# A change to a kernel

A Trainium2 kernel in raw Bass. Each change is traced through the code before it is run; then its result is given, and at the end why.

## The inputs

From the reference program:

~~~python
D_MODEL = 2048
BATCH = 1
SEQ = 256
DEPTH = 1
MEM_LEN = 256
EPS = 1e-6
GN_EPS = 1e-5
ROPE_THETA = 10000.0
HEAD_DIM = 64
ATT_Q_HEADS = 16
ATT_KV_HEADS = 2
ATT_WIDTH = ATT_Q_HEADS * HEAD_DIM
WINDOW = 128
BLOCK = 128
RET_HEADS = 4
RET_HEAD_DIM = 256
RET_WIDTH = RET_HEADS * RET_HEAD_DIM
RET_CHUNK = 128
MIX_WIDTH = ATT_WIDTH + RET_WIDTH
ATT_KV_WIDTH = ATT_KV_HEADS * HEAD_DIM
IN_COLS = ATT_WIDTH + 2 * ATT_KV_WIDTH + 4 * RET_WIDTH
XATT_HEADS = 4
XATT_HEAD_DIM = 128
XATT_WIDTH = XATT_HEADS * XATT_HEAD_DIM
PEER_HEADS = 8
PEER_N_KEYS = 128
PEER_N_EXPERTS = PEER_N_KEYS * PEER_N_KEYS
PEER_QUERY_DIM = 256
PEER_HALF_DIM = PEER_QUERY_DIM // 2
PEER_TOPK = 16
PEER_TOKEN_BLOCK = 128
kernel_name = "hymba_swa_retnet_peer_hybrid"
_drawn_inputs = setup_inputs
def setup_inputs(seed: int = 0) -> dict:
    key = jax.random.key(seed)
    ks = jax.random.split(key, 24)
    nrm = jax.random.normal
    f32 = jnp.float32
    def gain(k, n):
        return 1.0 + 0.02 * nrm(k, (DEPTH, n), f32)
    x = nrm(ks[0], (BATCH, SEQ, D_MODEL), f32)
    mem = nrm(ks[1], (BATCH, MEM_LEN, D_MODEL), f32)
    offsets = jax.random.randint(ks[2], (BATCH, 1), 0, 4096, dtype=jnp.int32)
    positions = offsets + jnp.arange(SEQ, dtype=jnp.int32)[None, :]
    return {
        "x": x,
        "mem": mem,
        "positions": positions,
        "mix_norm_gain": gain(ks[3], D_MODEL),
        "w_in": nrm(ks[4], (DEPTH, D_MODEL, IN_COLS), f32) * D_MODEL ** -0.5,
        "att_sinks": nrm(ks[5], (DEPTH, ATT_Q_HEADS), f32),
        "att_out_gain": gain(ks[6], ATT_WIDTH),
        "ret_out_gain": gain(ks[7], RET_WIDTH),
        "w_out": nrm(ks[8], (DEPTH, MIX_WIDTH, D_MODEL), f32) * MIX_WIDTH ** -0.5,
        "cross_norm_gain": gain(ks[9], D_MODEL),
        "mem_norm_gain": gain(ks[10], D_MODEL),
        "w_xq": nrm(ks[11], (DEPTH, D_MODEL, XATT_WIDTH), f32) * D_MODEL ** -0.5,
        "w_xk": nrm(ks[12], (DEPTH, D_MODEL, XATT_WIDTH), f32) * D_MODEL ** -0.5,
        "w_xv": nrm(ks[13], (DEPTH, D_MODEL, XATT_WIDTH), f32) * D_MODEL ** -0.5,
        "w_xo": nrm(ks[14], (DEPTH, XATT_WIDTH, D_MODEL), f32) * XATT_WIDTH ** -0.5,
        "ffn_norm_gain": gain(ks[15], D_MODEL),
        "w_peer_q": nrm(ks[16], (DEPTH, D_MODEL, PEER_HEADS * PEER_QUERY_DIM), f32) * D_MODEL ** -0.5,
        "peer_sub_keys": nrm(ks[17], (DEPTH, PEER_HEADS, 2, PEER_N_KEYS, PEER_HALF_DIM), f32) * PEER_HALF_DIM ** -0.5,
        "peer_u": nrm(ks[18], (DEPTH, PEER_N_EXPERTS, D_MODEL), f32) * D_MODEL ** -0.5,
        "peer_v": nrm(ks[19], (DEPTH, PEER_N_EXPERTS, D_MODEL), f32) * (PEER_HEADS * PEER_TOPK) ** -0.5,
        "final_norm_gain": 1.0 + 0.02 * nrm(ks[20], (D_MODEL,), f32),
    }
def setup_inputs(seed=0):
    import zlib
    import numpy as np
    out = dict(_drawn_inputs(seed))
    spreads = {}
    factors = {'att_sinks': 8.0,
     'att_out_gain': 4.74,
     'ret_out_gain': 8.0,
     'cross_norm_gain': 8.0,
     'mem_norm_gain': 8.0,
     'ffn_norm_gain': 52.975,
     'final_norm_gain': 8.286}
    for name, (base, spread) in spreads.items():
        noise = np.random.default_rng([zlib.crc32(name.encode()), seed]).standard_normal(out[name].shape)
        drawn = base * np.exp(spread * noise) if base else spread * noise
        out[name] = __import__('jax').numpy.asarray(drawn.astype(out[name].dtype))
    for name, factor in factors.items():
        out[name] = (out[name] * factor).astype(out[name].dtype)
    return out
~~~

## The kernel

This version passes the check below. Parts that the changes do not touch are left out, as marked.

~~~python
from contextlib import ExitStack
import concourse.bass as bass
from concourse import mybir
F32 = mybir.dt.float32
F32R = mybir.dt.float32r
BF16 = mybir.dt.bfloat16
I32 = mybir.dt.int32
U32 = mybir.dt.uint32
ALU = mybir.AluOpType
ACT = mybir.ActivationFunctionType
AX = mybir.AxisListType.X
P = 128
T = 256
TB = T // P
D = 2048
DC = D // P
EPS = 1e-6
GN_EPS = 1e-5
HD, QH, KVH = 64, 16, 2
RH, RD = 4, 256
XH, XD = 4, 128
PH, NK, TOPK = 8, 128, 16
HP = 2 * PH
# ... lines 24 to 26 left out
PW = 1024
RAW = 4
SPL = 3
BODY = 12
IN_TILES = [(0, 512), (512, 512), (1024, 256)] + [(QR + 512 * n, 512) for n in range(8)]
# ... lines 32 to 40 left out
V0 = U0 + 2 * NK
END = V0 + 2 * NK
# ... lines 43 to 52 left out
CHUNKS_PER_BODY = BODY // 2
C_TABLES, C_GATE = 48, 54
# ... lines 55 to 64 stand in the diff
H_AT = 0
# ... lines 66 to 68 left out
GN_AT = Y_AT + TB * D
QAT_AT = GN_AT + D
KT_AT = QAT_AT + 8 * T
P_AT = KT_AT + 2 * T
# ... lines 73 to 87 left out
IDENT_AT = BIG - P
IOTA_AT = IDENT_AT - P
GAIN_AT = IOTA_AT - 6 * DC
# ... lines 91 to 108 left out
S_AT = SK_AT + HP * P
assert ZL_AT + DC * T <= QPT_AT and ZH_AT >= QXT_AT + XH * T and TMP_AT + DC * T <= ZH_AT
TK_AT = S_AT + TB * HP * P
# ... lines 112 to 128 left out
def hymba_layer(nc, x, mem, x_t, mem_t, pos, gain_cols, gain_rows, w_front, w_u, w_v, sub_keys, sinks,
                ident_d, iota_d, mask_d, decay_d, zeta_d, xi_d, inv_d, u_rows, sparse_d, x2_dram, out, out_rows):
    ctx = ExitStack()
    with ctx:
        def sb(name, shape, dt=F32):
            return ctx.enter_context(nc.sbuf_tensor(name, shape, dt))
        def sem(name):
            return ctx.enter_context(nc.semaphore(name))
        in_big = ExitStack()
        in_big.enter_context(nc.sbuf_tensor("below_z", [P, ZH_AT], F32))
        zh = in_big.enter_context(nc.sbuf_tensor("zh", [P, DC, T], F32R))
# ... lines 140 to 143 left out
        whi = sb("whi", [P, SPL, PW], F32R)
        wlo = sb("wlo", [P, SPL, PW], F32R)
        iota = sb("iota", [P, P], BF16)
        stats = sb("stats", [P, 240])
        of_u = ExitStack()
        i2_table = of_u.enter_context(nc.sbuf_tensor("i2_table", [P, T], F32))
        hot2_rows = of_u.enter_context(nc.sbuf_tensor("hot2_rows", [P, 2, 2, 2, P], F32R))
# ... lines 151 to 164 stand in the diff
        x2_inverse = ps[:, 2, 0:T]
        parts_table = ps[:, 6, :].rearrange("p (a b) -> p a b", a=2)
        def at(off, *dims):
            n = 1
            for d in dims:
                n *= d
            v = big[:, off:off + n]
            if len(dims) == 2:
                v = v.rearrange("p (a b) -> p a b", a=dims[0])
            if len(dims) == 3:
                v = v.rearrange("p (a b c) -> p a b c", a=dims[0], b=dims[1])
            if len(dims) == 4:
                v = v.rearrange("p (a b c d) -> p a b c d", a=dims[0], b=dims[1], c=dims[2])
            return v
        ident = at(IDENT_AT, P)
        IOTA_F32 = at(IOTA_AT, P)
        H = at(H_AT, TB, IN_COLS)
# ... lines 182 to 208 left out
        GAIN = at(GAIN_AT, 6, DC)
# ... lines 210 to 223 left out
        S = at(S_AT, TB * PH, 2 * NK)
        W = at(0, NK, TD)
# ... lines 226 to 228 left out
        PICK_GATE, PICK_R = at(PICK_AT + 2 * P, P), at(PICK_AT + 3 * P, 1)
# ... lines 230 to 240 stand in the diff
        hi_done = sem("hi_done")
        lo_done = sem("lo_done")
        lo_v_done = sem("lo_v_done")
        used = sem("used")
        ident_in, gain_in = sem("ident_in"), sem("gain_in")
        xr_in = [sem(f"xr_in{i}") for i in range(TB)]
        x_in, mem_in = [sem(f"x_in{i}") for i in range(TB)], [sem(f"mem_in{i}") for i in range(TB)]
# ... lines 248 to 258 stand in the diff
        squares, var_ready, root_ready = sem("squares"), sem("var_ready"), sem("root_ready")
# ... lines 260 to 275 left out
                                                          sem("gates_ready"), sem("table_T"))
# ... lines 277 to 285 stand in the diff
            if first_count in (A_MEM, A_MEM2):
# ... lines 287 to 292 left out
        def _(sp):
            def load(n0, j, source, split=lo_done):
                sp.wait_ge(split, n0 + (j - RAW + 1))
                sp.dma_start(raw[:, j % RAW, :], source).then_inc(raw_in[j % RAW], 16)
            for j in range(RAW):
                sp.dma_start(raw[:, j, :], w_front[j]).then_inc(raw_in[j], 16)
# ... lines 299 to 304 left out
            for j in range(RAW, BODY):
                load(0, j, w_front[j])
                if j - RAW < len(constants):
                    dst, src, arrived = constants[j - RAW]
                    sp.dma_start(dst, src).then_inc(arrived, 16)
# ... lines 310 to 315 left out
            rest = 2 * NK // BODY * BODY
            for j in range(rest, 2 * NK):
                load(U0, j, w_u[j])
            for j in range(BODY):
                load(V0, j, w_v[j])
            with sp.Fori(1, 2 * NK // BODY) as i:
                for j in range(BODY):
                    load(i * BODY + (V0 - POOL_END), j, w_v[i * BODY + j], lo_v_done)
            for j in range(rest, 2 * NK):
# ... lines 325 to 333 stand in the diff
            def rest_of(n0, j):
                pool.wait_ge(hi_done, n0 + (j + 1))
                nc.gpsimd.tensor_tensor(wlo[:, j % SPL, :], raw[:, j % RAW, :], whi[:, j % SPL, :],
                                        ALU.subtract).then_inc(lo_done, 1)
# ... lines 338 to 359 stand in the diff
            act.dma_start(GAIN, gain_cols.rearrange("p (a b) -> p a b", a=6)).then_inc(gain_in, 16)
            for q in range(4):
                act.dma_start(XT[:, 4 * q:4 * q + 4, :], x_t[:, 4 * q:4 * q + 4, :]).then_inc(xT_in[q], 16)
            def load_rows(k):
                tb, cols = k // 2, slice(k % 2 * 1024, (k % 2 + 1) * 1024)
                act.dma_start(Y[:, tb, cols], x[0, tb * P:(tb + 1) * P, cols]).then_inc(x_in[tb], 16)
            def load_memory_rows(k):
                tb, cols = k // 2, slice(k % 2 * 1024, (k % 2 + 1) * 1024)
                act.dma_start(at(MEM_AT, TB, D)[:, tb, cols], mem[0, tb * P:(tb + 1) * P, cols]).then_inc(mem_in[tb], 16)
            def load_ident(_):
                act.dma_start(ident, ident_d).then_inc(ident_in, 16)
            def square_sum(src, col, unread):
                steps[0] += 1
                nc.scalar.activation(unread, src, ACT.Square, accum_out=stats[:, SS + col:SS + col + 1]).then_inc(squares, 1)
                act.wait_ge(squares, steps[0])
            def root(n, var, to, cols):
                act.wait_ge(var_ready, n)
                nc.scalar.activation(stats[:, to:to + cols], stats[:, var:var + cols], ACT.Sqrt).then_inc(root_ready, 1)
            def high(j, n0=0):
                act.wait_ge(raw_in[j % RAW], (n0 + (j // RAW * RAW + RAW)) * (16 // RAW))
                if not (isinstance(n0, int) and n0 + j < SPL):
                    act.wait_ge(used, n0 + (j - SPL + 1))
                nc.scalar.activation(whi[:, j % SPL, :], raw[:, j % RAW, :], ACT.Copy).then_inc(hi_done, 1)
            def split_high(v, b):
# ... lines 384 to 392 left out
                to = zh if v == A_X2 else xh
# ... lines 394 to 507 left out
            with act.Fori(C_GATE // CHUNKS_PER_BODY, NK // CHUNKS_PER_BODY) as i:
                for j in range(BODY):
                    high(j, i * BODY + U0)
                    if j % 2 == 1:
                        gelu_in_place(i * CHUNKS_PER_BODY - ACT_BANKS, j // 2 - 2 + ACT_BANKS)
            for j in range(NK // CHUNKS_PER_BODY * BODY, 2 * NK):
# ... lines 514 to 516 left out
            def high_v(n0, j):
# ... lines 518 to 525 stand in the diff
            act.wait_ge(gated, TOK_PAIRS)
            gated_high(0, 0)
            gated_high(0, 1)
            high_v(0, 1)
# ... lines 530 to 542 stand in the diff
                        act.dma_start(X_S[part, :], x2_dram[TD:T, cols]).then_inc(x_s_in, 16)
                    if j == 6:
# ... lines 545 to 587 stand in the diff
        def _(dve):
            n = [0]
            def step(ins):
                n[0] += 1
                ins.then_inc(dve_step, 1)
                dve.wait_ge(dve_step, n[0])
            def inverse_root(count, var, rt, to, cols, ready=None, scratch=None):
                v, t, r = stats[:, var:var + cols], stats[:, rt:rt + cols], stats[:, to:to + cols]
                dve.wait_ge(root_ready, count)
# ... lines 597 to 599 left out
                if scratch is not None:
# ... lines 601 to 607 left out
                    else:
                        ins.then_inc(ready, 1)
# ... lines 610 to 691 left out
            def in_tile(t):
                c0, w = IN_TILES[t]
# ... lines 694 to 701 left out
                if t == 2:
                    def twice(tb, k, x, other, op):
                        to = at(P_AT + tb * KVH * P, KVH, 2, HD)[:, :, :, k * HD // 2:(k + 1) * HD // 2]
# ... lines 705 to 707 left out
                elif t < 7:
                    half, tab = (HD // 2, 0) if t < 2 else (RD // 2, 32)
                    def in_place(tb, k, x, other, op):
                        to = H[:, tb, c0:c0 + w].rearrange("p (n two f) -> p n two f", two=2, f=half)
# ... lines 712 to 828 left out
            def out_tile(first, t, pieces, banks, other):
                dve.wait_ge(used, first + pieces * (t + 1))
                cols = slice(512 * t, 512 * t + 512)
# ... lines 832 to 1018 left out
            nc.vector.tensor_tensor(GE, GE, top1.unsqueeze(2).broadcast_to([P, 16, TOPK]), ALU.mult).then_inc(gates_ready, 1)
# ... lines 1020 to 1025 left out
            rest = at(TK_AT + T, T)
            high = hot2_rows[:, 0].rearrange("p a b c -> p (a b c)")[:, 0:T]
            step(nc.vector.tensor_copy(rest, ps[:, 5, 0:T]))
            step(nc.vector.tensor_copy(high, rest))
            nc.vector.tensor_copy(parts_table[:, 0, :], high)
            step(nc.vector.tensor_tensor(parts_table[:, 1, :], rest, high, ALU.subtract))
# ... lines 1032 to 1038 stand in the diff
            for k in range(2):
                ins = nc.vector.tensor_scalar(IDX[k].bitcast(I32), IDX[k], ROW_OF[:, k:k + 1], None, ALU.add)
            ins.then_inc(picks, 1)
            assert c == C_TABLES and C_ONES - c == 4
# ... lines 1043 to 1061 left out
            def take_chunk(k0, c, pairs):
                dve.wait_ge(gelu_done, k0 + (c + 1 - C_ONES))
# ... lines 1064 to 1066 left out
            def gate_step(i, j, last=None):
# ... lines 1068 to 1077 left out
                nc.vector.reduce_sum(gates, ps[:, 4 + q % 2, :].rearrange("p (m h k) -> p m k h", m=2, h=2), AX).then_inc(joined_parts, 1)
                if j % 2 == 0:
                    take_chunk(i * CHUNKS_PER_BODY + (C_GATE - CHUNKS_PER_BODY), j // 2 - 2 + CHUNKS_PER_BODY, g)
                dve.wait_ge(act_taken, i * CHUNKS_PER_BODY + (C_ONES + 1 + j // 2))
# ... lines 1082 to 1100 left out
            joins_done = C_GATE + full * CHUNKS_PER_BODY + left // 2
            takes_done = joins_done - 2
            def v_step(j, split=True):
                if split:
# ... lines 1105 to 1125 stand in the diff
                    return
                if slot > 1:
                    dve.wait_ge(rows_taken, P + slot - 1)
                acc = X_GAINED if slot % 2 else X_S
                nc.vector.scalar_tensor_tensor(acc, row, weight, acc, ALU.mult, ALU.add).then_inc(rows_taken, 1)
            for k in range(takes_done, NK - 1):
                take_chunk(0, k, TOK_PAIRS)
# ... lines 1133 to 1158 stand in the diff
                    assert done[1] == P
                    dve.wait_ge(rows_taken, 2 * P)
                    step(nc.vector.tensor_tensor(X_S, X_S, X_GAINED, ALU.add))
# ... lines 1162 to 1183 stand in the diff
            step(nc.vector.reciprocal(LAST_R, LAST_ROOT))
# ... lines 1185 to 1197 stand in the diff
                for ready, count in counts:
                    pe.wait_ge(ready, count)
# ... lines 1200 to 1209 left out
            def rows_piece(n, c0, width, last_chunk, banks, at_chunk=0, half_done=None):
                pe.wait_ge(lo_done, n + 1)
                s = n % SPL
                for tb in range(TB):
                    for c in range(PW // width):
                        m = c0 + c
                        t = slice(tb * P, (tb + 1) * P)
                        cols = slice(c * width, (c + 1) * width)
# ... lines 1218 to 1221 left out
                ins.then_inc(used, 1)
            def cols_piece(n, c0, last_chunk, banks, hi=xh, lo=xl):
                pe.wait_ge(lo_done, n + 1)
                s = n % SPL
                for c in range(2):
                    for b in range(4):
                        m = c0 + c
                        cols = slice(c * 512 + b * P, c * 512 + (b + 1) * P)
# ... lines 1230 to 1264 left out
            def p_transposes(b):
# ... lines 1266 to 1270 left out
                for m in range(8):
                    at_row = m * P // w * (w + 1) + m * P % w
# ... lines 1273 to 1443 left out
            def u_piece(i, j):
# ... lines 1445 to 1448 left out
                for c in range(8):
                    m = j % 2 * 8 + c
                    cols = slice(c * P, (c + 1) * P)
                    sums = ps[:, j // 2 % ACT_BANKS, :]
                    nc.tensor.matmul(sums[:, 0:2 * TD], whi[:, s, cols], x_parts[:, :, m, 0:TD], start=m == 0, stop=False,
                                     skip_group_check=True)
                    ins = nc.tensor.matmul(sums[:, TD:2 * TD], wlo[:, s, cols], xh[:, m, 0:TD], start=False, stop=m == DC - 1,
                                           skip_group_check=True)
# ... lines 1457 to 1490 left out
            last = slice(P, 2 * P)
# ... lines 1492 to 1498 left out
            first = C_GATE // CHUNKS_PER_BODY
# ... lines 1500 to 1510 left out
            for j in range(BODY):
                u_piece(first + full, j)
                if j < left:
                    gate_products(full, j)
# ... lines 1515 to 1562 stand in the diff
                    for b in range(2):
                        ins = nc.tensor.matmul(ps[:, b, 2 * TD:512], FOLD, SUMS[:, b * 64:(b + 1) * 64],
                                               start=False, stop=False, skip_group_check=True)
# ... lines 1566 to 1591 stand in the diff
TILE_END = []
for _c, _w in IN_TILES:
    TILE_END.append((TILE_END[-1] if TILE_END else W_IN) + DC * _w // PW)
# ... lines 1595 to 1681 left out
def kernel(**inputs):
# ... lines 1683 to 1689 left out
    front = [_pieces(w_in[:, c:c + w], w) for c, w in IN_TILES]
# ... lines 1691 to 1697 stand in the diff
    decay = np.where(diff[None] >= 0, np.exp(np.maximum(diff, 0)[None] * lg[:, None, None]), 0.0) * RD ** -0.5
# ... lines 1699 to 1703 left out
    by_chunk = [g.reshape(DC, P).T for g in (a["mix_norm_gain"][0], a["mem_norm_gain"][0],
                                             np.concatenate([a["att_out_gain"][0], a["ret_out_gain"][0]]),
# ... lines 1706 to 1712 stand in the diff
        "pos": a["positions"].astype(np.int32).reshape(TB, P).T,
        "gains": np.concatenate(by_chunk, 1), "gain_rows": np.stack([a["ffn_norm_gain"][0], a["final_norm_gain"]]),
        "w_front": np.concatenate(front), "w_u": u, "w_v": v,
        "sub_keys": a["peer_sub_keys"][0].reshape(HP, NK, P).transpose(2, 0, 1).reshape(P, HP * NK),
        "sinks": a["att_sinks"].reshape(1, QH),
# ... lines 1718 to 1728 left out
    x2_dram = nc.dram_tensor("x2_scratch", (T, D), F32, kind="Internal").ap()
# ... lines 1730 to 1736 left out
~~~

## The check

Each version is built for the chip and then run in the instruction-level simulator with its race detector on. The run must end, and the outputs must be finite and agree with the reference within bounds. A version can fail by a data race, a semaphore race, a deadlock, NaN or inf, wrong values, a read of memory that it has not written, or a refusal by the build. The simulator fills memory that was never written with NaN and refuses most reads of bytes that still belong to an earlier tile.

## Change 1, to the kernel above

~~~diff
--- before.py
+++ after.py
@@ -55,10 +55,19 @@
 C_ONES = C_GATE - 2
 TD, TS, PARTS, PD = 224, 32, 4, 512
 TOK_PAIRS = TD // 2
-GROUPS = P // 4
+RING_U, RING_V = 16, 12
 ACT_BANKS = 3
 POOL_END = V0 + 8
 FOLD_BODY, LAST_ROWS = 10, 242
+OPENING, SPARE_BLOCKS = 8, 5
+def issued_u(d):
+    return OPENING + d // 2 if d < 12 else 26 + (d - 12) // 2 if d < 16 else 28 + (d - 16) * 3 // 4
+def taken_u(d):
+    return 14 + d * 3 // 4 if d < 12 else 31 + (d - 12) * 3 // 4
+def issued_v(e):
+    return 118 + e * 3 // 4 if e < 8 else 135 + (e - 8) // 2 if e < 12 else 137 + (e - 12) * 21 // 25
+def taken_v(e):
+    return 132 + e * 4 // 5 if e < 8 else 140 + (e - 8) * 21 // 25
 PAIRS_PER_BODY = 10
 assert POOL_END == V0 + BODY - RAW and POOL_END % BODY == 0 and CHUNKS_PER_BODY % ACT_BANKS == 0
 BIG = NK * T
@@ -151,14 +160,13 @@
         of_u.enter_context(nc.sbuf_tensor("hot_skew", [P, 16], F32))
         hot1_row = of_u.enter_context(nc.sbuf_tensor("hot1_row", [P, 2, P], F32R))
         of_u.close()
-        gate_hi = sb("gate_hi", [P, 2, T], F32R)
-        gate_lo = sb("gate_lo", [P, 2, T], F32R)
-        sb("rest_of_gates", [P, 576])
+        gate_parts = sb("gate_parts", [P, SPL, 2, TD], F32R)
+        sb("rest_of_gates", [P, 256])
         first = ExitStack()
         x_parts = first.enter_context(nc.sbuf_tensor("x_parts", [P, 2, DC, T], F32R))
         xh, xl = x_parts[:, 0], x_parts[:, 1]
         first.close()
-        x2_back = sb("x2_back", [P, TB, D])
+        x2_back = sb("x2_back", [P, 2, TB, PW])
         gather_low = sb("gather_low", [P, 2, 4, PD])
         ps = ctx.enter_context(nc.psum_tensor("ps", [P, 8, 512], F32))
         i1_table = ps[:, 3, 0:T]
@@ -230,11 +238,14 @@
         SUMS, WEIGHTS = at(PICK_AT, P), at(PICK_AT + P, P)
         IDX = [at(IDX_AT + k * P, P) for k in range(2)]
         X_S, X_GAINED, GAIN_S, LAST_GAIN_S = (at(TK_AT + k * PD, PD) for k in range(4))
-        GATHERED = [gather_low[:, 0], gather_low[:, 1]] + [x2_back[:, k, :].rearrange("p (a b) -> p a b", a=4) for k in range(2)]
+        RING = [gather_low[:, 0], gather_low[:, 1]] + [x2_back[:, k].rearrange("p a (b c) -> p (a b) c", c=PD) for k in (1, 0)]
+        ROW = [RING[k // 4][:, k % 4, :] for k in range(RING_U)]
+        FIRST = x2_back[:, 0].rearrange("p a b -> p (a b)")[:, 0:8 * TD].rearrange("p (a b) -> p a b", a=8)
+        SUM_SQ, ONE_SQ = (at(TK_AT + 4 * PD + k * TD, TD) for k in range(2))
         LATE = at(TK_AT + PD, ACT_BANKS, TD)
         v_rows = w_v.rearrange("k p (h w) -> (k p h) w", h=2)
         SQ, OUT = at(0, DC, TD), at(DC * TD, DC, TD)
-        COPY = at(2 * DC * TD, 4, 2 * TD)
+        SECOND = at(2 * DC * TD, 8, TD)
         LAST_VAR, LAST_ROOT, LAST_R, LAST_T = (at(10240 + k * TD, TD) for k in range(4))
         LAST_ONES = at(12288, P)
         raw_in = [sem(f"raw_in{i}") for i in range(RAW)]
@@ -248,11 +259,13 @@
         xT_in, memT_in = [sem(f"xT_in{i}") for i in range(4)], [sem(f"memT_in{i}") for i in range(2)]
         const_in, keys_in = sem("const_in"), sem("keys_in")
         sparse_in, x_s_in, gain_s_in, last_gain_s_in = sem("sparse_in"), sem("x_s_in"), sem("gain_s_in"), sem("last_gain_s_in")
-        row_in = [sem(f"row_in{i}") for i in range(4)]
+        row_in = [sem(f"row_in{i}") for i in range(RING_U)]
         picks, rows_taken, residual_in = sem("picks"), sem("rows_taken"), sem("residual_in")
         folded, sparse_gelu, norm_folded, sparse_out = sem("folded"), sem("sparse_gelu"), sem("norm_folded"), sem("sparse_out")
-        ones_ready, bank_copied, sq_act, sq_dve, last_sums = (sem("ones_ready"), sem("bank_copied"), sem("sq_act"), sem("sq_dve"),
-                                                              sem("last_sums"))
+        ones_ready, sq_act, last_sums = sem("ones_ready"), sem("sq_act"), sem("last_sums")
+        block_done, first_joined, first_squared, first_gained = (sem("block_done"), sem("first_joined"), sem("first_squared"),
+                                                                 sem("first_gained"))
+        second_joined, last_root_ready, y_first = sem("second_joined"), sem("last_root_ready"), sem("y_first")
         sums_joined, y_out = sem("sums_joined"), sem("y_out")
         angle_in, sink_in = sem("angle_in"), sem("sink_in")
         x2_out, x2_in, out_done = sem("x2_out"), sem("x2_in"), sem("out_done")
@@ -277,9 +290,8 @@
         gelu_done, act_taken = sem("gelu_done"), sem("act_taken")
         hot1, hot2, gate_mat, gated = sem("hot1"), sem("hot2"), sem("gate_mat"), sem("gated")
         joined_parts = sem("joined_parts")
-        ghi_done, glo_done = sem("ghi_done"), sem("glo_done")
+        ghi_done, glo_done, glo_pool_done = sem("ghi_done"), sem("glo_done"), sem("glo_pool_done")
         dve_step = sem("dve_step")
-        rows_done = sem("rows_done")
         def act_source(first_count, m):
             if first_count == A_X:
                 return XT[:, m, :]
@@ -325,9 +337,9 @@
                 load(V0 - POOL_END, j, w_v[j], lo_v_done)
             sp.wait_ge(sparse_out, 1)
             sp.dma_start(out_rows, X_GAINED).then_inc(out_done, 16)
-            for k in range(4):
-                sp.wait_ge(y_out, k + 1)
-                sp.dma_start(out[:, 4 * k:4 * k + 4, :], OUT[:, 4 * k:4 * k + 4, :]).then_inc(out_done, 16)
+            for ready, count, m0, m1 in ((y_out, 1, 8, 12), (y_first, 1, 0, SPARE_BLOCKS), (y_out, 2, 12, 16), (y_out, 3, SPARE_BLOCKS, 8)):
+                sp.wait_ge(ready, count)
+                sp.dma_start(out[:, m0:m1, :], OUT[:, m0:m1, :]).then_inc(out_done, 16)
             sp.wait_ge(out_done, 80)
         @block.gpsimd
         def _(pool):
@@ -338,22 +350,45 @@
             with pool.Fori(0, POOL_END // BODY) as i:
                 for j in range(BODY):
                     rest_of(i * BODY, j)
-            def gather_group(k, g, table):
-                n = k * GROUPS + g
-                if n in (2, 3):
+            def gate_rest(j):
+                pool.wait_ge(ghi_done, j + 1)
+                nc.gpsimd.tensor_tensor(gate_parts[:, j % SPL, 1, :], W[:, j % NK, :], gate_parts[:, j % SPL, 0, :],
+                                        ALU.subtract).then_inc(glo_pool_done, 1)
+            def gather(at_row, table, index):
+                nc.gpsimd.indirect_dma_start(ROW[at_row], None, table,
+                                             bass.IndirectOffsetOnAxis(index.bitcast(I32), 0)).then_inc(row_in[at_row], 16)
+            def gather_u(d):
+                if d == 12:
                     pool.wait_ge(residual_in, 1)
-                if n >= 4:
-                    pool.wait_ge(rows_taken, 4 * (n - 3))
-                for q in range(4):
-                    nc.gpsimd.indirect_dma_start(GATHERED[n % 4][:, q, :], None, table,
-                                                 bass.IndirectOffsetOnAxis(IDX[k].bitcast(I32)[:, 4 * g + q:4 * g + q + 1], 0)
-                                                 ).then_inc(row_in[n % 4], 16)
-            pool.wait_ge(picks, 1)
-            pool.wait_ge(used, V0)
-            for g in range(GROUPS):
-                gather_group(0, g, u_rows)
-            for g in range(GROUPS):
-                gather_group(1, g, v_rows)
+                if d >= RING_U:
+                    pool.wait_ge(rows_taken, d - RING_U + 1)
+                gather(d % RING_U, u_rows, IDX[0][:, d:d + 1])
+            def gather_v(e):
+                if e < 8:
+                    pool.wait_ge(rows_taken, P - RING_U + e + 1)
+                if e == 8:
+                    pool.wait_ge(residual_in, 2)
+                if e >= RING_V:
+                    pool.wait_ge(rows_taken, P + e - RING_V + 1)
+                gather(e % RING_V, v_rows, IDX[1][:, e:e + 1])
+            asked = [0, 0]
+            for j in range(OPENING, 2 * NK):
+                gate_rest(j)
+                if j == OPENING:
+                    pool.wait_ge(picks, 1)
+                    pool.wait_ge(used, V0)
+                while asked[0] < P and j >= issued_u(asked[0]):
+                    gather_u(asked[0])
+                    asked[0] += 1
+                while asked[1] < P and j >= issued_v(asked[1]):
+                    gather_v(asked[1])
+                    asked[1] += 1
+            assert asked == [P, P]
+            pool.wait_ge(first_gained, 8)
+            pool.wait_ge(last_root_ready, 1)
+            for m in range(SPARE_BLOCKS):
+                ins = nc.gpsimd.tensor_tensor(OUT[:, m, :], FIRST[:, m, :], LAST_R, ALU.mult)
+            ins.then_inc(y_first, 1)
         @block.scalar
         def _(act):
             steps = [0]
@@ -518,8 +553,8 @@
                 act.wait_ge(raw_in[j % RAW], (n0 + (j // RAW * RAW + RAW + V0 // RAW * RAW)) * (16 // RAW))
                 act.wait_ge(used, n0 + (V0 + j - SPL + 1))
                 nc.scalar.activation(whi[:, (V0 + j) % SPL, :], raw[:, j % RAW, :], ACT.Copy).then_inc(hi_done, 1)
-            def gated_high(k0, k):
-                nc.scalar.activation(gate_hi[:, k % 2, 0:TD], W[:, k0 + k, :], ACT.Copy).then_inc(ghi_done, 1)
+            def gated_high(k0, j):
+                nc.scalar.activation(gate_parts[:, j % SPL, 0, :], W[:, k0 + j, :], ACT.Copy).then_inc(ghi_done, 1)
             assert V0 % RAW == 0
             high_v(0, 0)
             gelu_in_place(0, NK - 2)
@@ -530,13 +565,15 @@
             act.wait_ge(used, V0)
             gelu_in_place(0, NK - 1)
             high_v(0, 2)
+            gated_high(0, 2)
+            def load_back(h, tb):
+                act.dma_start(x2_back[:, h, tb, :], x2_dram[tb * P:(tb + 1) * P, h * PW:(h + 1) * PW]).then_inc(x2_in, 16)
             for j in range(3, BODY):
                 high_v(0, j)
                 if j == 4:
                     act.wait_ge(act_taken, NK)
                 if j in (5, 8):
-                    tb = j // 8
-                    act.dma_start(x2_back[:, tb, :], x2_dram[tb * P:(tb + 1) * P, :]).then_inc(x2_in, 16)
+                    load_back(0, j // 8)
                 for p in range(PARTS):
                     part, cols = slice(p * TS, (p + 1) * TS), slice(p * PD, (p + 1) * PD)
                     if j == 3:
@@ -545,43 +582,35 @@
                         act.dma_start(GAIN_S[part, :], gain_rows[0, cols].partition_broadcast(TS)).then_inc(gain_s_in, 16)
                     if j == 9:
                         act.dma_start(LAST_GAIN_S[part, :], gain_rows[1, cols].partition_broadcast(TS)).then_inc(last_gain_s_in, 16)
-                if j % 2 == 0:
-                    gated_high(0, j // 2)
+                gated_high(0, j)
             with act.Fori(1, FOLD_BODY) as i:
                 for j in range(BODY):
                     high_v(i * BODY, j)
-                    if j % 2 == 0:
-                        gated_high(i * CHUNKS_PER_BODY, j // 2)
+                    gated_high(i * BODY, j)
             for j in range(BODY):
                 high_v(FOLD_BODY * BODY, j)
-                if j % 2 == 0:
-                    gated_high(FOLD_BODY * CHUNKS_PER_BODY, j // 2)
+                gated_high((FOLD_BODY * BODY + j) % NK - j, j)
                 if j == 2:
                     act.wait_ge(folded, 1)
                     nc.scalar.activation(WEIGHTS.rearrange("p (a b) -> p a b", a=2), ps[:, 0:2, 2 * TD:512], ACT.Gelu,
                                          scale=PICK_R).then_inc(sparse_gelu, 1)
+                if j in (3, 4):
+                    load_back(1, j - 3)
             with act.Fori(FOLD_BODY + 1, 2 * NK // BODY) as i:
                 for j in range(BODY):
                     high_v(i * BODY, j)
-                    if j % 2 == 0:
-                        gated_high(i * CHUNKS_PER_BODY, j // 2)
+                    gated_high(i * BODY - NK, j)
             for j in range(2 * NK // BODY * BODY, 2 * NK):
                 high_v(0, j)
-                if j % 2 == 0:
-                    gated_high(0, j // 2)
+                gated_high(-NK, j)
+                for c in range((j % RAW) * 2, (j % RAW) * 2 + 2):
+                    act.wait_ge(first_squared, c + 1)
+                    nc.scalar.activation(FIRST[:, c, :], FIRST[:, c, :], ACT.Copy, scale=GAIN[:, 5, c:c + 1]).then_inc(first_gained, 1)
             root(10, VAR + N_LAST, ROOT + N_LAST, 1)
-            def bank_squares(b):
-                nc.scalar.activation(SQ[:, 2 * b:2 * b + 2, :], ps[:, b, 0:2 * TD].rearrange("p (a b) -> p a b", a=2),
-                                     ACT.Square).then_inc(sq_act, 1)
-            act.wait_ge(glo_done, NK)
-            act.wait_ge(rows_done, 1)
-            for b in (1, 2, 0):
-                if b == 0:
-                    act.wait_ge(bank_copied, 1)
-                bank_squares(b)
-            act.wait_ge(rows_done, 2)
-            for b in (4, 5):
-                bank_squares(b)
+            act.wait_ge(glo_pool_done, 2 * NK - OPENING)
+            for c in range(8):
+                act.wait_ge(second_joined, c + 1)
+                nc.scalar.activation(SQ[:, c, :], SECOND[:, c, :], ACT.Square).then_inc(sq_act, 1)
             act.wait_ge(var_ready, 11)
             nc.scalar.activation(LAST_ROOT, LAST_VAR, ACT.Sqrt).then_inc(root_ready, 1)
         @block.vector
@@ -1032,7 +1061,7 @@
             step(nc.vector.tensor_copy(PICK, ps[:, 7, 0:385]))
             i1, i2 = PICK[:, 0:P], PICK[:, P:2 * P]
             nc.vector.scalar_tensor_tensor(IDX[0], i1, float(NK), i2, ALU.mult, ALU.add)
-            step(nc.vector.scalar_tensor_tensor(IDX[1], i2, 2.0 * NK, i1, ALU.mult, ALU.add))
+            step(nc.vector.scalar_tensor_tensor(IDX[1], i2, float(NK), i1, ALU.mult, ALU.add))
             for k, rows in ((0, PARTS), (1, 2)):
                 ins = nc.vector.tensor_scalar(IDX[k], IDX[k], float(rows), None, ALU.mult)
             step(ins)
@@ -1105,21 +1134,18 @@
                     dve.wait_ge(hi_done, V0 + j + 1)
                     s = (V0 + j) % SPL
                     nc.vector.tensor_tensor(wlo[:, s, :], raw[:, j % RAW, :], whi[:, s, :], ALU.subtract).then_inc(lo_v_done, 1)
-                if j % 2 == 0:
-                    dve.wait_ge(ghi_done, j // 2 + 1)
-                    nc.vector.tensor_tensor(gate_lo[:, j // 2 % 2, 0:TD], W[:, j // 2, :],
-                                            gate_hi[:, j // 2 % 2, 0:TD], ALU.subtract).then_inc(glo_done, 1)
-            def gathered(k, slot):
-                n = k * GROUPS + slot // 4
-                if slot % 4 == 0:
-                    dve.wait_ge(row_in[n % 4], 64 * (n // 4 + 1))
-                return GATHERED[n % 4][:, slot % 4, :]
+                if j < OPENING:
+                    dve.wait_ge(ghi_done, j + 1)
+                    nc.vector.tensor_tensor(gate_parts[:, j % SPL, 1, :], W[:, j, :], gate_parts[:, j % SPL, 0, :],
+                                            ALU.subtract).then_inc(glo_done, 1)
             def u_row(slot):
-                row = gathered(0, slot)
+                dve.wait_ge(row_in[slot % RING_U], 16 * (slot // RING_U + 1))
+                row = ROW[slot % RING_U]
                 nc.vector.tensor_tensor_reduce(row, row, X_GAINED, 1.0, 0.0, ALU.mult, ALU.add,
                                                SUMS[:, slot:slot + 1]).then_inc(rows_taken, 1)
             def v_row(slot):
-                row = gathered(1, slot)
+                dve.wait_ge(row_in[slot % RING_V], 16 * (P // RING_U + slot // RING_V + 1))
+                row = ROW[slot % RING_V]
                 weight = WEIGHTS[:, slot:slot + 1]
                 if slot == 1:
                     nc.vector.tensor_scalar(X_GAINED, row, weight, None, ALU.mult).then_inc(rows_taken, 1)
@@ -1133,26 +1159,50 @@
                 if k + 2 < NK:
                     join(0, k + 2)
             v_step(0, split=False)
-            v_step(2, split=False)
+            v_step(1, split=False)
             take_chunk(0, NK - 1, TOK_PAIRS)
             done = [0, 0]
-            for j in range(4, 2 * NK):
+            def joined_block(c, to, done):
+                nc.vector.reduce_sum(to[:, c, :], ps[:, c, 0:2 * TD].rearrange("p (h t) -> p t h", h=2), AX).then_inc(done, 1)
+            def first_block(c):
+                if c < 7:
+                    dve.wait_ge(block_done, c + 1)
+                else:
+                    dve.wait_ge(used, V0 + NK)
+                joined_block(c, FIRST, first_joined)
+            def square_first(c):
+                dve.wait_ge(first_joined, c + 1)
+                if c == 0:
+                    nc.vector.tensor_tensor(SUM_SQ, FIRST[:, c, :], FIRST[:, c, :], ALU.mult).then_inc(first_squared, 1)
+                    return
+                step(nc.vector.tensor_tensor(ONE_SQ, FIRST[:, c, :], FIRST[:, c, :], ALU.mult))
+                dve.wait_ge(first_squared, c)
+                nc.vector.tensor_tensor(SUM_SQ, SUM_SQ, ONE_SQ, ALU.add).then_inc(first_squared, 1)
+            for j in range(2, 2 * NK):
+                if j == NK + 1:
+                    first_block(0)
+                    first_block(1)
                 if j == 2 * NK - 1:
                     dve.wait_ge(norm_folded, 1)
                     nc.vector.tensor_scalar(stats[:, VAR + N_LAST:VAR + N_LAST + 1], ps[:, 2, 2 * TD:2 * TD + 1], 1.0 / D, EPS,
                                             ALU.mult, ALU.add).then_inc(var_ready, 1)
                 v_step(j, split=V0 + j >= POOL_END)
+                if j == NK + 1:
+                    for c in range(2, 8):
+                        first_block(c)
+                if j > NK + BODY and j % BODY == 0 and j // BODY - FOLD_BODY - 2 < 8:
+                    square_first(j // BODY - FOLD_BODY - 2)
                 if j == 13:
                     dve.wait_ge(x_s_in, 16 * PARTS)
                     dve.wait_ge(gain_s_in, 16 * PARTS)
                     step(nc.vector.tensor_tensor(X_GAINED, X_S, GAIN_S, ALU.mult))
-                while done[0] < P and j >= (14 if done[0] < 8 else 20) + done[0] * 3 // 4:
+                while done[0] < P and j >= taken_u(done[0]):
                     u_row(done[0])
                     done[0] += 1
                 if j == FOLD_BODY * BODY + 6:
                     dve.wait_ge(sparse_gelu, 1)
                     step(nc.vector.tensor_tensor(WEIGHTS, WEIGHTS, PICK_GATE, ALU.mult))
-                while done[1] < P and j >= FOLD_BODY * BODY + 7 + done[1] * 7 // 8:
+                while done[1] < P and j >= taken_v(done[1]):
                     v_row(done[1])
                     done[1] += 1
                 if j == LAST_ROWS:
@@ -1162,22 +1212,16 @@
                     nc.vector.tensor_tensor_reduce(X_GAINED, X_S, X_S, 1.0, 0.0, ALU.mult, ALU.add,
                                                    stats[:, SPARSE_R:SPARSE_R + 1]).then_inc(rows_taken, 1)
             assert done == [P, P]
+            dve.wait_ge(glo_pool_done, 2 * NK - OPENING)
+            dve.wait_ge(first_squared, 8)
             nc.vector.memset(LAST_ONES, 1.0).then_inc(ones_ready, 1)
             inverse_root(10, VAR + N_LAST, ROOT + N_LAST, R + N_LAST, 1)
             dve.wait_ge(last_gain_s_in, 16 * PARTS)
             nc.vector.scalar_tensor_tensor(X_GAINED, X_S, stats[:, R + N_LAST:R + N_LAST + 1], LAST_GAIN_S,
                                            ALU.mult, ALU.mult).then_inc(sparse_out, 1)
-            def bank_squares(k, b):
-                bank = ps[:, b, 0:2 * TD]
-                step(nc.vector.tensor_copy(COPY[:, k, :], bank))
-                nc.vector.tensor_tensor(SQ[:, 2 * b:2 * b + 2, :].rearrange("p a b -> p (a b)"), COPY[:, k, :], bank,
-                                        ALU.mult).then_inc(sq_dve, 1)
-            dve.wait_ge(rows_done, 1)
-            nc.vector.tensor_copy(COPY[:, 0, :], ps[:, 0, 0:2 * TD]).then_inc(bank_copied, 1)
-            bank_squares(1, 3)
-            dve.wait_ge(rows_done, 2)
-            bank_squares(2, 6)
-            bank_squares(3, 7)
+            for c in range(8):
+                dve.wait_ge(block_done, 7 + c + 1)
+                joined_block(c, SECOND, second_joined)
             dve.wait_ge(last_sums, 1)
             nc.vector.tensor_scalar(LAST_VAR, ps[:, 0, 0:TD], 1.0 / D, EPS, ALU.mult, ALU.add).then_inc(var_ready, 1)
             dve.wait_ge(root_ready, 11)
@@ -1185,13 +1229,17 @@
             step(nc.vector.tensor_tensor(LAST_T, LAST_R, LAST_R, ALU.mult))
             step(nc.vector.tensor_tensor(LAST_T, LAST_T, LAST_VAR, ALU.mult))
             step(nc.vector.tensor_scalar(LAST_T, LAST_T, -0.5, 1.5, ALU.mult, ALU.add))
-            step(nc.vector.tensor_tensor(LAST_R, LAST_R, LAST_T, ALU.mult))
-            dve.wait_ge(bank_copied, 1)
-            for k in range(4):
-                for m in range(4 * k, 4 * k + 4):
-                    x3 = ps[:, m // 2, m % 2 * TD:(m % 2 + 1) * TD] if m > 1 else COPY[:, 0, m * TD:(m + 1) * TD]
-                    ins = nc.vector.scalar_tensor_tensor(OUT[:, m, :], x3, GAIN[:, 5, m:m + 1], LAST_R, ALU.mult, ALU.mult)
+            nc.vector.tensor_tensor(LAST_R, LAST_R, LAST_T, ALU.mult).then_inc(last_root_ready, 1)
+            dve.wait_ge(last_root_ready, 1)
+            for k in range(2):
+                for c in range(4 * k, 4 * k + 4):
+                    ins = nc.vector.scalar_tensor_tensor(OUT[:, 8 + c, :], SECOND[:, c, :], GAIN[:, 5, 8 + c:9 + c], LAST_R,
+                                                         ALU.mult, ALU.mult)
                 ins.then_inc(y_out, 1)
+            dve.wait_ge(first_gained, 8)
+            rest = slice(SPARE_BLOCKS, 8)
+            nc.vector.tensor_tensor(OUT[:, rest, :], FIRST[:, rest, :],
+                                    LAST_R.unsqueeze(1).broadcast_to([P, 8 - SPARE_BLOCKS, TD]), ALU.mult).then_inc(y_out, 1)
         @block.tensor
         def _(pe):
             def transpose_pair(v, b, rows, counts):
@@ -1515,48 +1563,50 @@
             assert first + full + 1 == 2 * NK // BODY
             for j in range(2 * NK - 2 * NK // BODY * BODY):
                 u_piece(2 * NK // BODY, j)
-            def v_products(s, g, half, chunks, first=False, last=False):
-                for c in chunks:
-                    m = half * 8 + c
-                    cols = slice(c * P, (c + 1) * P)
-                    out = ps[:, m // 2, m % 2 * TD:(m % 2 + 1) * TD]
-                    opens = first and m % 2 == 0
-                    nc.tensor.matmul(out, whi[:, s, cols], gate_hi[:, g, 0:TD], start=opens, stop=False, skip_group_check=True)
-                    nc.tensor.matmul(out, whi[:, s, cols], gate_lo[:, g, 0:TD], start=False, stop=False, skip_group_check=True)
-                    ins = nc.tensor.matmul(out, wlo[:, s, cols], gate_hi[:, g, 0:TD], start=False, stop=last, skip_group_check=True)
-                return ins
-            def v_piece(n0, k0, j, first=False):
-                if j % 2 == 0:
-                    pe.wait_ge(glo_done, k0 + (j // 2 + 1))
-                if isinstance(n0, int) and n0 + V0 + j < POOL_END:
+            def v_block(s, c, first=False, last=False):
+                cols = slice(c * P, (c + 1) * P)
+                g = (s - V0) % SPL
+                nc.tensor.matmul(ps[:, c, 0:2 * TD], whi[:, s, cols], gate_parts[:, g].rearrange("p k t -> p (k t)"),
+                                 start=first, stop=False, skip_group_check=True)
+                return nc.tensor.matmul(ps[:, c, TD:2 * TD], wlo[:, s, cols], gate_parts[:, g, 0, :],
+                                        start=False, stop=last, skip_group_check=True)
+            def v_ready(n0, j):
+                if isinstance(n0, int) and n0 + j < OPENING:
+                    pe.wait_ge(glo_done, n0 + j + 1)
                     pe.wait_ge(lo_done, V0 + j + 1)
                 else:
+                    pe.wait_ge(glo_pool_done, n0 + (j + 1 - OPENING))
                     pe.wait_ge(lo_v_done, n0 + (V0 - POOL_END + j + 1))
-                s, g, half = (V0 + j) % SPL, j // 2 % 2, j % 2
-                if first and j == 0:
-                    v_products(s, g, half, range(4, 8), True)
-                    pe.wait_ge(act_taken, NK)
-                    ins = v_products(s, g, half, range(4), True)
-                else:
-                    ins = v_products(s, g, half, range(8), first)
+            def v_piece(n0, j):
+                v_ready(n0, j)
+                for c in range(8):
+                    ins = v_block((V0 + j) % SPL, c)
                 ins.then_inc(used, 1)
+            def residual(h):
+                pe.wait_ge(x2_in, 32 * (h + 1))
+                for c in range(8):
+                    for tb, w in ((0, P), (1, TD - P)):
+                        ins = nc.tensor.matmul(ps[:, c, tb * P:tb * P + w], x2_back[:, h, tb, c * P:(c + 1) * P], ident[:, 0:w],
+                                               start=False, stop=False, skip_group_check=True)
+                ins.then_inc(residual_in, 1)
             pe.wait_ge(gated, TOK_PAIRS)
             pe.wait_ge(act_taken, NK - 2)
-            for j in range(BODY):
-                v_piece(0, 0, j, first=j < 2)
+            v_ready(0, 0)
+            for c in (2, 3, 4, 5, 6, 7, 0, 1):
+                if c == 0:
+                    pe.wait_ge(act_taken, NK)
+                ins = v_block(V0 % SPL, c, first=True)
+            ins.then_inc(used, 1)
+            for j in range(1, BODY):
+                v_piece(0, j)
             with pe.Fori(1, 2) as i:
                 for j in range(BODY):
-                    v_piece(i * BODY, i * CHUNKS_PER_BODY, j)
-            pe.wait_ge(x2_in, 32)
-            for m in range(DC):
-                for tb, w in ((0, P), (1, TD - P)):
-                    c0 = m % 2 * TD + tb * P
-                    ins = nc.tensor.matmul(ps[:, m // 2, c0:c0 + w], x2_back[:, tb, m * P:(m + 1) * P], ident[:, 0:w],
-                                           start=False, stop=False, skip_group_check=True)
-            ins.then_inc(residual_in, 1)
+                    v_piece(i * BODY, j)
+            residual(0)
             with pe.Fori(2, FOLD_BODY) as i:
                 for j in range(BODY):
-                    v_piece(i * BODY, i * CHUNKS_PER_BODY, j)
+                    v_piece(i * BODY, j)
+            last_first = NK - 1 - FOLD_BODY * BODY
             for j in range(BODY):
                 if j == 1:
                     pe.wait_ge(rows_taken, P)
@@ -1566,26 +1616,37 @@
                     ins.then_inc(folded, 1)
                 if j == 2:
                     pe.wait_ge(sparse_gelu, 1)
-                v_piece(FOLD_BODY * BODY, FOLD_BODY * CHUNKS_PER_BODY, j)
+                if j not in (last_first, last_first + 1):
+                    v_piece(FOLD_BODY * BODY, j)
+                    continue
+                v_ready(FOLD_BODY * BODY, j)
+                for c in range(8):
+                    if j > last_first:
+                        pe.wait_ge(first_joined, c + 1)
+                    ins = v_block((V0 + j) % SPL, c, first=j > last_first, last=j == last_first)
+                    if j == last_first and c < 7:
+                        ins.then_inc(block_done, 1)
+                ins.then_inc(used, 1)
+            residual(1)
             with pe.Fori(FOLD_BODY + 1, 2 * NK // BODY) as i:
                 for j in range(BODY):
-                    v_piece(i * BODY, i * CHUNKS_PER_BODY, j)
-            v_piece(0, 0, 2 * NK - 4)
+                    v_piece(i * BODY, j)
+            v_piece(0, 2 * NK - 4)
             pe.wait_ge(rows_taken, 2 * P + 1)
             nc.tensor.matmul(ps[:, 2, 2 * TD:2 * TD + 1], FOLD, stats[:, SPARSE_R:SPARSE_R + 1],
                              start=False, stop=False, skip_group_check=True).then_inc(norm_folded, 1)
-            v_piece(0, 0, 2 * NK - 3)
+            v_piece(0, 2 * NK - 3)
             pe.wait_ge(var_ready, 10)
-            pe.wait_ge(glo_done, NK)
-            for half in range(2):
-                pe.wait_ge(lo_v_done, END - POOL_END - 1 + half)
-                v_products((END - 2 + half) % SPL, (NK - 1) % 2, half, range(8), last=True).then_inc(rows_done, 1)
+            v_piece(0, 2 * NK - 2)
+            v_ready(0, 2 * NK - 1)
+            for c in range(8):
+                v_block((END - 1) % SPL, c, last=True).then_inc(block_done, 1)
             pe.wait_ge(ones_ready, 1)
-            for b, ready, count in ((0, sq_act, 3), (1, sq_act, 3), (2, sq_act, 3), (3, sq_dve, 1),
-                                    (4, sq_act, 4), (5, sq_act, 5), (6, sq_dve, 2), (7, sq_dve, 3)):
-                pe.wait_ge(ready, count)
-                for m in (2 * b, 2 * b + 1):
-                    ins = nc.tensor.matmul(ps[:, 0, 0:TD], LAST_ONES, SQ[:, m, :], start=m == 0, stop=m == DC - 1)
+            pe.wait_ge(second_joined, 1)
+            nc.tensor.matmul(ps[:, 0, 0:TD], LAST_ONES, SUM_SQ, start=True, stop=False)
+            for c in range(8):
+                pe.wait_ge(sq_act, c + 1)
+                ins = nc.tensor.matmul(ps[:, 0, 0:TD], LAST_ONES, SQ[:, c, :], start=False, stop=c == 7)
             ins.then_inc(last_sums, 1)
 BATCH = [(g, tb, h0, h1, w) for g in range(KVH) for tb, h0, h1, w in
          ((0, 8 * g, 8 * g + 8, P), (1, 8 * g, 8 * g + 4, 2 * P), (1, 8 * g + 4, 8 * g + 8, 2 * P))]
@@ -1691,7 +1752,7 @@
     for name in ("w_xk", "w_out", "w_xq", "w_xv", "w_xo", "w_peer_q"):
         front += tiles(a[name][0])
     u = a["peer_u"][0].reshape(NK, NK, 2, 8, P).transpose(1, 2, 4, 3, 0).reshape(2 * NK, P, PW)
-    v = a["peer_v"][0].reshape(NK, NK, 2, PW).transpose(1, 2, 0, 3).reshape(2 * NK, P, PW)
+    v = a["peer_v"][0].reshape(NK, NK, 2, PW).transpose(2, 1, 0, 3).reshape(2 * NK, P, PW)
     lg = np.log1p(-np.exp2(-5.0 - np.arange(RH)))
     i = np.arange(P)
     diff = i[None, :] - i[:, None]
@@ -1706,7 +1767,7 @@
                                              a["cross_norm_gain"][0], a["ffn_norm_gain"][0], a["final_norm_gain"])]
     part, token = i // TS, i % TS
     sparse = np.concatenate([i[:, None] == T - P + (token - TS)[None, :], token[:, None] == token[None, :],
-                             part[:, None], (part // 2 * 2 * P + part % 2)[:, None]], 1)
+                             part[:, None], (part // 2 * 2 * P * NK + part % 2)[:, None]], 1)
     arrays = {
         "x": a["x"], "mem": a["mem"],
         "x_t": a["x"][0].reshape(T, DC, P).transpose(2, 1, 0), "mem_t": a["mem"][0].reshape(T, DC, P).transpose(2, 1, 0),
~~~

### Trace

1. Hunks in order.
- Constants: `RING_U, RING_V = 16, 12`, `OPENING, SPARE_BLOCKS = 8, 5`, four schedule functions.
- SBUF: `gate_parts` [P,3,2,224], pad 256, `x2_back` [P,2,TB,PW].
- Views: `ROW`, `FIRST`, `SUM_SQ`, `ONE_SQ`, `SECOND`.
- Semaphores: 16 `row_in`, `block_done`, `first_*`, `second_joined`, `last_root_ready`, `y_first`, `glo_pool_done`.
- SP: output stores regrouped.
- Pool: `gate_rest`, single-row gathers, five `OUT` blocks.
- ACT: `gated_high` per piece, `load_back`, gain on `FIRST`, squares of `SECOND`.
- DVE: `IDX[1]`, ring reads, joins, squares, tail.
- PE: `v_block`, one bank per block, two passes, `residual(h)`.
- Host: `v` is half-major; row offsets.

2. Space. Old gates: 512+512+576 = 1600 words. New: 3·2·224+256 = 1600. `x2_back` stays 4096 words. Semaphores grow by about 18; the total cannot be formed, lines left out.

3. Ring layout. `ROW[0..7]` is `gather_low`, `ROW[8..11]` is `x2_back[:,1]`, `ROW[12..15]` is `x2_back[:,0]`. `FIRST` is words 0..1791 of `x2_back[:,0]`. `gather_u(12)` waits `residual_in`≥1, so half 0 is consumed first. The last u rows there are d=124..127; `first_block` runs on DVE at j=129, behind PE waits (`rows_taken`≥P at piece 121, then `block_done`), so the rows are read before `FIRST` is written. The v ring uses rows 0..11 only.

4. `load_back(1, ·)` over `ROW[8..11]`. It follows `act.wait_ge(folded, 1)`, and `folded` follows `pe.wait_ge(rows_taken, P)`: u rows 120..123 are done. `gather_v(8)` waits `residual_in`≥2. `x2_in`: do half-1 increments fill the 32 wait? They are issued at ACT pieces 123 and 124, which need `used` past `residual(0)`. The 64 wait counts all four DMAs. Closed.

5. `row_in` counts. Each of the 16 semaphores reaches 16·8 after u. v slot e waits 16·(8+e//12+1): e=0 gives 144, e=12 gives 160, e=127 (row 7) gives 304 = 128+11·16. `gather_v(e<8)` waits `rows_taken`≥113+e, the read of u row 112+e, the last user of row e. `gather_v(e≥12)` waits 128+e−11, the read of v row e−12, assuming `v_row(0)` increments once (lines left out). One DMA is in flight per semaphore.

6. Gate slots. ACT writes slot j%3 after `high_v` waits `used`≥V0+j−2, meaning piece j−3 is finished. Pool read that slot's high part before PE's `glo_pool_done` wait, so `used` covers it too. `gated_high(0,2)` needs `gated`, as the old ordering gave for later chunks. PE uses g=(s−V0)%3=j%3; BODY=12 keeps this across loops. Chunk index: fold body j=8 gives (128%128−8)+8=0; later `i*BODY-NK+j`; tail 252−128=124. Pool uses `W[:, j % NK]`. `glo_pool_done` for piece n is n−7, matching `n0+j+1-OPENING`. Is `W[:,127]` taken before use? `act.wait_ge(act_taken, NK)` at j=4 covers it.

7. Opening cycle. DVE runs `v_step(0)`, `v_step(1)` before `take_chunk(0,127)`; these need `ghi_done` 1, 2, given before `gelu_in_place(0, NK-1)`. PE piece 0 banks 0, 1 wait `act_taken`≥NK. ACT `high_v(0,3)` waits `used`≥V0+1; DVE's take needs only the gelu, issued earlier. `v_step(2)` follows the take. Bank 2 is opened first: with `ACT_BANKS`=3, chunk 125 uses bank 2, 126 bank 0, 127 bank 1. `act_taken`≥NK−2 covers through chunk 125 if the count is k+1; consistent with NK covering 127.

8. Cycle check, u gathers. Pool iteration j needs `used`≥V0+j−2; PE piece j needs pool `gate_rest(j)` and DVE `v_step(j)`. d=11: issued 13, taken 22. d=12: issued 26, waits `residual(0)`, which follows piece 23; pieces ≤23 need only pool and DVE ≤23. Taken 31. d=16: issued 28, needs row 0 taken (j=14). d=28: issued 37, needs row 12 (j=31). d=127: issued 111, needs row 111 (j=105), taken 117. DVE needs never precede issue. PE piece 121 needs 128 rows, done at DVE j=117.

9. v gathers. e=0: issued 118, needs u row 112 (j=106); e=7: issued 123, needs row 119 (j=111). e=8: issued 135, waits `residual(1)`, after piece 131. Taken: e=0 at 132, e=7 at 137, e=8 at 140. e=12: issued 137, needs row 0 (132). e=20: issued 143, needs row 8 (140). e=127: issued 233, needs row 115 (229), taken 239 ≤ 242. DVE reaching j=140 needs `hi_done` for 140, so `used` to piece 137, so pool 137: available. `assert done[1] == P` and `asked` hold.

10. Mid join. `last_first`=7, piece 127 closes, piece 128 reopens. PE piece 128 waits `lo_v_done` for 128 (DVE j=128) then `first_joined`. DVE j=129 joins 0, 1, then `v_step(129)` needs ACT `high_v(129)`: `used`≥V0+127, piece 126 done. No cycle. Block 7 waits `used`≥V0+128, piece 127. Bank c is read only after its last matmul, and rewritten after `first_joined`≥c+1. Fold sums in banks 0, 1 columns 448..511: gelu read finishes before piece 122 via `sparse_gelu`.

11. Written bits. The Trainium skill, PSUM page, states that a first matmul clears the bank's bits. Matmul one writes 0:448, matmul two adds into 224:448. The residual adds into 0:224. The norm fold into bank 2 column 448 uses `start=False` after piece 128 cleared the bits, so it overwrites. FOLD into banks 0, 1 follows piece 0's clear. Correct. DVE reads bank 2 at j=255 after `norm_folded`; PE runs piece 253 meanwhile on bank 2? `v_piece(0, 2*NK-3)` precedes `wait_ge(var_ready, 10)`. DVE j=255's read could overlap it. DVE arrives there after `v_step(254)`, needing `hi_done` for 254, so `used` through piece 251 only. Piece 253 now writes all eight banks, bank 2 included, columns 0:448. In the old code odd piece 253 was half 1, m=8..15, banks 4..7, so bank 2 was left alone by design.

12. Is the pair ordered? DVE's read of `ps[:, 2, 448]` waits `norm_folded`, incremented by the matmul just before piece 253. PE's piece 253 waits `v_ready`: `glo_pool_done` and `lo_v_done` for 253, incremented at DVE j=253, before the read at j=255. `var_ready` 10 is waited only after piece 253. Nothing orders the DVE read against piece 253's bank 2 writes. The bytes are disjoint, but the Trainium skill, PSUM page, states that disjoint columns of one bank and quadrant still collide between a TensorE write and a VectorE read. The same question for the gelu at piece 121: the wait `sparse_gelu` stands at j==2, after piece 121, which now writes banks 0, 1; old piece 121 was odd, banks 4..7. ACT reads `ps[:, 0:2, 448:512]` after `folded` alone, concurrent with piece 121, whose waits come from ACT j=1. This corrects step 10: an unordered pair, met earlier.

13. Remainder. `SUM_SQ` at TK_AT+2048; squares at j=144..228, c=0..7. `SECOND` overlays W chunks 32..39, written after `glo_pool_done`≥248. `v_rows` index: row=((h·128+i2)·128+i1)·2+w, matching `IDX[1]`·2 + h·32768+w. `out_done`: five DMAs, 80. `block_done`: 7+8=15. No Pool operand is in PSUM.

14. Weighing. Counts, indices and cycles close. Two PE-write against reader pairs on one bank lose their ordering because every piece now touches every bank: first the ACT gelu on banks 0, 1 during piece 121, then DVE on bank 2 during piece 253. The columns are disjoint, so a byte-level detector would pass them; a bank-level one would not. The forecast is a PSUM bank conflict.

Verdict before the run: it fails with a data race (chance of passing: 38 in 100).

### Result

The version failed with a data race.

~~~text
PsumBankConflict: PSUM bank conflict (core 0): Activation READ(ps) and the earlier PE WRITE(ps) both use PSUM bank 0, partitions 0-31, and nothing orders them: the earlier instruction is PE instruction #9454 and engine Activation is only synchronized with PE instructions through #9452.
Prior Instruction I-13011 :  PE Matmult out=[dt.float32@ps_set+224:[[4096, 128], [1, 224]]] in=[dt.float32r@gate_parts_set+448:[[1344, 128], [1, 224]], dt.float32r@wlo_set+2048:[[3072, 128], [1, 128]]] start_tensor_calc=False stop_tensor_calc=False tile_size=(128, 128) tile_position=(0, 0) 
Current Instruction I-3647 : ACT Activation wait:S[folded]>=1 out=[dt.float32@big_set+29064:[[32768, 128], [1, 128]]] in=[dt.float32@ps_set+448:[[4096, 128], [512, 2], [1, 64]], 0, dt.float32@big_set+29320:[[32768, 128], [1, 1]], 0] func=ActivationFunctionType.Gelu  update:S[sparse_gelu]++1
~~~

## Trying a fix

Steps 12 and 14 found this. Activation's READ is instruction I-3647, the gelu on columns 448 to 511; PE's WRITE, #9454, is piece 121's `wlo` matmul into bank 0. Fold #9452 is the last PE instruction ordered. The repair needs `sparse_gelu` before piece 121; likewise `var_ready` before piece 253.

~~~diff
--- before.py
+++ after.py
@@ -1615,5 +1615,4 @@
                                                start=False, stop=False, skip_group_check=True)
                     ins.then_inc(folded, 1)
-                if j == 2:
                     pe.wait_ge(sparse_gelu, 1)
                 if j not in (last_first, last_first + 1):
@@ -1636,6 +1635,6 @@
             nc.tensor.matmul(ps[:, 2, 2 * TD:2 * TD + 1], FOLD, stats[:, SPARSE_R:SPARSE_R + 1],
                              start=False, stop=False, skip_group_check=True).then_inc(norm_folded, 1)
+            pe.wait_ge(var_ready, 10)
             v_piece(0, 2 * NK - 3)
-            pe.wait_ge(var_ready, 10)
             v_piece(0, 2 * NK - 2)
             v_ready(0, 2 * NK - 1)
~~~

Both readers finish before PE writes their banks again. The new risk is a cycle. ACT's gelu follows `high_v` for piece 122, which needs `used` through piece 119 only. DVE's `var_ready` follows `v_step(254)`, whose high part needs `used` through piece 251; PE has issued piece 252 by then. Both waits close. No count or space changes. The joins, overlays and tail after piece 121 have not yet run, and remain the main doubt. Chance of passing: 80 in 100.

The patched version passed the check.

The run confirms that, with both hunks, the simulator's check finds no fault; the patched version was not run on a chip. The patch cures the fault: each reader is done before PE writes its bank. The waits hold whole pieces, so blocks 2 to 7 of piece 121 lose their overlap with the gelu, and the seven blocks of piece 253 outside bank 2 theirs with DVE's read. No run tested the patch without the `var_ready` hunk, so the need for that hunk rests on the code alone.

## Why change 1 failed

The rule comes from the Trainium skill, "PSUM — Partial Sum Buffer": two engines in one bank and quadrant collide even on disjoint columns. In the kernel before the change the same late `sparse_gelu` wait sufficed, since an odd piece wrote only banks 4..7.

A chip would be harmed when the accesses overlap: by that page, status 1004 and mostly wrong reads, here into `WEIGHTS`.

The trace in hindsight. Step 12 decided it: it saw the late `sparse_gelu` wait and named what protected the old code. Step 10 had closed that place on "finishes before piece 122", true but leaving piece 121 unordered; step 12 reopened it. Step 2's "about 18" semaphores recounts to 17: 12 more `row_in`, 8 new, 3 removed. The counts of steps 5, 8, 9 and 13 recount as written. Step 14's doubt is settled: the check works by bank and quadrant. The failing run stopped before the bank 2 pair of steps 11 and 12, and the patched version orders it, so no run shows that pair failing. Step 12 places the increment of `glo_pool_done` on DVE; Pool makes it, in `gate_rest`, and the conclusion stands. Step 5 wrongly calls the increment in `v_row(0)` left out: slot 0 reaches the printed `nc.vector.scalar_tensor_tensor(acc, row, weight, acc, ALU.mult, ALU.add).then_inc(rows_taken, 1)`. Step 7 did rest on left-out lines, for the meaning of `act_taken`.

To carry over. When a change alters which PSUM banks a matmul piece writes, list every ScalarE or VectorE access, read or write and at any columns, to those banks in the quadrants that the piece writes. Check that each is ordered with every matmul that now writes its bank and quadrant, since the old position of a wait may have relied on the next piece using other banks.
